# A change to a kernel

A Trainium2 kernel in Tile. Each change is traced through the code before it is run; then its result is given, and at the end why.

## The inputs

From the reference program:

~~~python
D_MODEL = 2048
BATCH = 1
SEQ = 256
DEPTH = 2
GRID_W = 64
HEAD_DIM = 128
N_MIX_HEADS = 12
N_KV_HEADS = 4
N_MEM_HEADS = 4
N_MEM = 256
NA_WIN_H = 8
NA_WIN_W = 16
Q_BLOCK = 128
D_FF = 4 * D_MODEL
ROPE_THETA = 10000.0
EPS = 1e-6
N_MIXERS = 2
N_A_LAYERS = (DEPTH + 1) // N_MIXERS
N_B_LAYERS = DEPTH // N_MIXERS
MIX_WIDTH = N_MIX_HEADS * HEAD_DIM
KV_WIDTH = N_KV_HEADS * HEAD_DIM
MEM_WIDTH = N_MEM_HEADS * HEAD_DIM
A_IN_WIDTH = 3 * MIX_WIDTH + MEM_WIDTH
B_IN_WIDTH = MIX_WIDTH + 2 * KV_WIDTH + MEM_WIDTH
CAT_WIDTH = MIX_WIDTH + MEM_WIDTH
kernel_name = "hybrid_natten_axialgqa_encoder"
_drawn_inputs = setup_inputs
def setup_inputs(seed: int = 0) -> dict:
    key = jax.random.key(seed)
    ks = jax.random.split(key, 16)
    f32 = jnp.float32
    def dense(k, shape, fan_in):
        return jax.random.normal(k, shape, f32) * (fan_in ** -0.5)
    def gain(k, shape):
        return 1.0 + 0.02 * jax.random.normal(k, shape, f32)
    return {
        "x": jax.random.normal(ks[0], (BATCH, SEQ, D_MODEL), f32),
        "mem": jax.random.normal(ks[1], (BATCH, N_MEM, D_MODEL), f32),
        "mem_norm": gain(ks[2], (D_MODEL,)),
        "attn_norm": gain(ks[3], (DEPTH, D_MODEL)),
        "mlp_norm": gain(ks[4], (DEPTH, D_MODEL)),
        "a_w_in": dense(ks[5], (N_A_LAYERS, D_MODEL, A_IN_WIDTH), D_MODEL),
        "a_rpb": 0.1 * jax.random.normal(ks[6], (N_A_LAYERS, N_MIX_HEADS, 2 * NA_WIN_H - 1, 2 * NA_WIN_W - 1), f32),
        "b_w_in": dense(ks[7], (N_B_LAYERS, D_MODEL, B_IN_WIDTH), D_MODEL),
        "b_q_norm": gain(ks[8], (N_B_LAYERS, HEAD_DIM)),
        "b_k_norm": gain(ks[9], (N_B_LAYERS, HEAD_DIM)),
        "w_mem_kv": dense(ks[10], (DEPTH, D_MODEL, 2 * MEM_WIDTH), D_MODEL),
        "w_o": dense(ks[11], (DEPTH, CAT_WIDTH, D_MODEL), CAT_WIDTH),
        "w_up": dense(ks[12], (DEPTH, D_MODEL, D_FF), D_MODEL),
        "w_down": dense(ks[13], (DEPTH, D_FF, D_MODEL), D_FF),
        "final_norm": gain(ks[14], (D_MODEL,)),
    }
def setup_inputs(seed=0):
    import zlib
    import numpy as np
    out = dict(_drawn_inputs(seed))
    spreads = {}
    factors = {'mem_norm': 8.0,
     'attn_norm': 7.34,
     'a_rpb': 3.061,
     'b_q_norm': 8.0,
     'b_k_norm': 8.0,
     'final_norm': 2.789}
    for name, (base, spread) in spreads.items():
        noise = np.random.default_rng([zlib.crc32(name.encode()), seed]).standard_normal(out[name].shape)
        drawn = base * np.exp(spread * noise) if base else spread * noise
        out[name] = __import__('jax').numpy.asarray(drawn.astype(out[name].dtype))
    for name, factor in factors.items():
        out[name] = (out[name] * factor).astype(out[name].dtype)
    return out
~~~

## The kernel

This version passes the check below. Lines that stand in the diff are not repeated here, as marked.

~~~python
import math
from contextlib import ExitStack
import numpy as np
import concourse.bass as bass
import concourse.tile as tile
from concourse import mybir
from concourse._compat import with_exitstack
F32 = mybir.dt.float32
F32R = mybir.dt.float32r
AF = mybir.ActivationFunctionType
ALU = mybir.AluOpType
AX = mybir.AxisListType
P = 128
D = 2048
SEQ = 256
NT = SEQ // P
KT = D // P
DFF = 8192
HD = 128
NH = 12
NKV = 4
NMH = 4
GRID_W = 64
WIN_H, WIN_W = 8, 16
ROWS = SEQ // GRID_W
THETA = 10000.0
EPS = 1e-6
SCALE = HD**-0.5
CH = 2048
HALF = CH // 2
# ... lines 31 to 48 stand in the diff
    const = ctx.enter_context(tc.tile_pool(name="const", bufs=1))
    wpool = ctx.enter_context(tc.tile_pool(name="wpool", bufs=1))
# ... lines 51 to 76 stand in the diff
    pending: list = []
    LOOK = 3
    def prep_to(n):
        while state["prep"] < min(n, 2 * len(plan)):
            i = state["prep"]
# ... lines 82 to 94 stand in the diff
        pending.append((state["tick"] + n, fn, args))
    def tick():
        state["tick"] += 1
        while True:
            due = [x for x in pending if x[0] <= state["tick"]]
            if not due:
# ... lines 101 to 151 stand in the diff
    def rstd_of(ss, n, name):
        w = ss.shape[-1]
        v = small.tile([P, w], F32, tag="rs_v", name=f"{name}_v")
        nc.vector.tensor_scalar(v, ss, 1.0 / n, EPS, op0=ALU.mult, op1=ALU.add)
        r = small.tile([P, w], F32, tag="rs_r", name=f"{name}_r")
        nc.gpsimd.tensor_tensor(r, v, mhalf[:, :w], op=ALU.pow)
        return r
    def transposed(dst, srcs, ks, which):
        for a in range(0, len(ks), 2):
            pt = ps_att.tile([P, 2, SEQ], F32, tag="att", name="pt_n")
            for b, k in enumerate(ks[a : a + 2]):
# ... lines 163 to 184 stand in the diff
        s = work.tile([P, SEQ], F32, tag="sum_s", name=f"{name}_s")
        nc.vector.tensor_tensor(s, ps[:, :SEQ], a, op=ALU.add)
        return s
    def attend(qT, kT, v, head, cat, bias=None, gap=1):
# ... lines 189 to 195 stand in the diff
        if bias is not None:
            over = bass.AP(tensor=bias.tensor, offset=bias.offset,
                           ap=[bias.ap[0], [2 * GRID_W, NT], [1, SEQ]])
            nc.vector.scalar_tensor_tensor(sc, sc_ps, SCALE, over, op0=ALU.mult, op1=ALU.add)
            nc.vector.tensor_reduce(nm, sc, axis=AX.X, op=ALU.max, negate=True)
            src, scale = sc, 1.0
        else:
            mx = small.tile([P, NT], F32, tag="mx", name="mx")
            nc.vector.tensor_reduce(mx, sc_ps, axis=AX.X, op=ALU.max)
            nc.vector.tensor_scalar(nm, mx, -SCALE, None, op0=ALU.mult)
            src, scale = sc_ps, SCALE
        for s in range(NT):
            nc.scalar.activation(sc[:, s, :], src[:, s, :], AF.Exp, bias=nm[:, s : s + 1], scale=scale,
                                 accum_out=sm[:, s : s + 1])
        rs = small.tile([P, NT], F32, tag="rs", name="rs")
        nc.vector.reciprocal(rs, sm)
        for s in range(NT):
            nc.vector.tensor_scalar(sc[:, s, :], sc[:, s, :], rs[:, s : s + 1], None, op0=ALU.mult)
        later(gap, attend2, sc, v, head, cat, gap)
    def attend2(sc, v, head, cat, gap):
        pt = ps_att.tile([P, NT, SEQ], F32, tag="att", name="pt_a")
        for s in range(NT):
# ... lines 218 to 294 stand in the diff
        for hd in range(g * GH, (g + 1) * GH):
            add_s(t["w_aq"][hd], get("nT"), a_q_done(hd))
# ... lines 297 to 304 stand in the diff
        s = small.tile([P, NT], F32, tag="ss0", name="ss_t")
        nc.vector.tensor_reduce(s, ssq[which], axis=AX.X, op=ALU.add)
        return s
    def o_done(layer, nb):
        def f(w):
            which = 2 * layer
            for i in range(NT):
                hs = h[:, i, nb * 512 : (nb + 1) * 512]
                nc.vector.tensor_tensor(hs, w.ps[i], hs, op=ALU.add)
                sum_squares(which, i, nb)
            if nb == 0:
                box["hT"] = big.tile([P, KT, 512], F32R, tag="big", name=f"hT{layer}")
            later(1, transposed, box["hT"], [h[:, i, :] for i in range(NT)],
                  list(range(nb * 4, nb * 4 + 4)), (G_M0, G_M1)[layer])
            if nb == 3:
                def inv():
                    v = small.tile([P, NT], F32, tag="rs_v", name="mlp_v")
                    nc.vector.tensor_scalar(v, total(which), 1.0 / D, EPS, op0=ALU.mult, op1=ALU.add)
                    box["inv"] = keep.tile([P, NT], F32, tag="inv", name="inv")
                    nc.vector.reciprocal(box["inv"], v)
                later(2, inv)
        return f
    def up_done(layer, part, m):
        def f(w):
            if m == 0 and part == 0:
                box["h1"] = big.tile([P, KT, 512], F32R, tag="big", name=f"h1_{layer}")
            h1 = box["h1"]
            s = summed(w.ps, "up")
# ... lines 333 to 339 stand in the diff
                hs = h[:, i, nb * 512 : (nb + 1) * 512]
                nc.vector.scalar_tensor_tensor(hs, w.ps[i], box["inv"][:, i : i + 1], hs,
                                               op0=ALU.mult, op1=ALU.add)
# ... lines 343 to 383 stand in the diff
            for b in range(2):
# ... lines 385 to 393 stand in the diff
            nc.scalar.activation(y.rearrange("p a b -> p (a b)"), w.ps[i], AF.Copy, scale=box["rstd"][:, i : i + 1])
            y2 = work.tile([P, 4, HD], F32, tag="b_y2", name="b_y2")
            nc.scalar.activation(y2, y, AF.Square)
            ss = small.tile([P, 4], F32, tag="b_ss", name="b_ss")
            nc.vector.tensor_reduce(ss, y2, axis=AX.X, op=ALU.add)
            r = rstd_of(ss, HD, "b_r")
            nc.vector.tensor_tensor(y, y, r[:, :, None].to_broadcast([P, 4, HD]), op=ALU.mult)
            o = work.tile([P, 4, HD], F32, tag="b_o", bufs=3, name="b_o")
            nc.vector.tensor_tensor(o, y, cg[:, i, None, :].to_broadcast([P, 4, HD]), op=ALU.mult)
            yv = y.rearrange("p h (a b c) -> p h a b c", a=2, b=2)
            y2v = y2.rearrange("p h (a b c) -> p h a b c", a=2, b=2)
            sv = sg[:, i, :].rearrange("p (a b c) -> p a b c", a=2, b=2)
            for a in range(2):
                for b in range(2):
                    nc.vector.tensor_tensor(y2v[:, :, a, b, :], yv[:, :, a, 1 - b, :],
                                            sv[:, None, a, b, :].to_broadcast([P, 4, 32]), op=ALU.mult)
            nc.vector.tensor_tensor(o, o, y2, op=ALU.add)
# ... lines 411 to 436 stand in the diff
        for i in range(NT):
# ... lines 438 to 467 stand in the diff
def m_chunks(w):
# ... lines 469 to 474 stand in the diff
    nh = rpb.shape[0]
    cols = np.arange(GRID_W)
    c0 = np.clip(cols - WIN_W // 2, 0, GRID_W - WIN_W)
    inside = (cols[None, :] >= c0[:, None]) & (cols[None, :] < c0[:, None] + WIN_W)
    dc = np.clip(cols[None, :] - cols[:, None] + WIN_W - 1, 0, 2 * WIN_W - 2)
    res = np.full((nh, 2, GRID_W, BJ, GRID_W), MASKED, np.float32)
    for r in range(2):
        for j in range(BJ):
            dr = j + ROWS + 1 - r
            res[:, r, :, j, :] = np.where(inside[None], rpb[:, dr][:, dc], np.float32(MASKED))
    return res.reshape(nh, P, BJ * GRID_W)
def rope_angles():
    tok = np.arange(SEQ)
    half = HD // 2
    inv = np.power(np.float32(THETA), -np.arange(0, half, 2, dtype=np.float32) / np.float32(half)).astype(np.float32)
    row = (tok // GRID_W).astype(np.float32)[:, None] * inv
    col = (tok % GRID_W).astype(np.float32)[:, None] * inv
    ang = np.concatenate([row, row, col, col], axis=1)
    sign = np.repeat(np.array([-1, 1, -1, 1], np.float32), half // 2)
    return np.cos(ang).astype(np.float32), (np.sin(ang) * sign).astype(np.float32)
def kernel(**inputs):
    import concourse.bacc as _bacc
    from concourse.bass_utils import run_bass_kernel_spmd as _run
    a = {k: np.asarray(v) for k, v in inputs.items()}
    a_in, b_in = a["a_w_in"][0], a["b_w_in"][0]
    mix, memw = NH * HD, NMH * HD
    cos, sin = rope_angles()
    def by_tile(x):
# ... lines 503 to 516 stand in the diff
        "w_aq": s_chunks(a_in[:, :mix]),
        "w_ak": s_chunks(a_in[:, mix : 2 * mix]),
        "w_av": m_chunks(a_in[:, 2 * mix : 3 * mix]),
        "w_aqm": s_chunks(a_in[:, 3 * mix :]),
        "w_b": m_chunks(b_in),
    }
    for i in range(2):
        arrays[f"w_km{i}"] = s_chunks(a["w_mem_kv"][i][:, :memw])
        arrays[f"w_vm{i}"] = m_chunks(a["w_mem_kv"][i][:, memw:])
        arrays[f"w_o{i}"] = m_chunks(a["w_o"][i])
        arrays[f"w_up{i}"] = s_chunks(a["w_up"][i])
        arrays[f"w_down{i}"] = m_chunks(a["w_down"][i])
    nc = _bacc.Bacc("TRN2", target_bir_lowering=False, num_devices=1)
    t = {
        n: nc.dram_tensor(f"in_{n}", v.shape, mybir.dt.from_np(v.dtype), kind="ExternalInput").ap()
        for n, v in arrays.items()
    }
    out = nc.dram_tensor("out_0", (SEQ, D), F32, kind="ExternalOutput").ap()
    with tile.TileContext(nc) as tc:
        encoder_kernel(tc, t, out)
    r = _run(nc, [{f"in_{n}": v for n, v in arrays.items()}], core_ids=[0])
    return r.results[0]["out_0"].reshape(1, SEQ, D)
~~~

## The check

Each version is built for the chip and then run in the instruction-level simulator with its race detector on. The run must end, and the outputs must be finite and agree with the reference within bounds. A version can fail by a data race, a semaphore race, a deadlock, NaN or inf, wrong values, a read of memory that it has not written, or a refusal by the build. The simulator fills memory that was never written with NaN and refuses most reads of bytes that still belong to an earlier tile. Tile gives a tile its slot at its first write; tiles of one tag take their slots in the order in which the code first writes them, while other ready work may be reordered; a deadlock over slots is found when the kernel is built. The race detector takes semaphore waits and drains, with what follows from them, as order. Queue order serves between TensorE's matmuls and transposes, except in the row-tile case below; on another engine it does not order a compute instruction's write after an earlier compute instruction's read, whatever the distance. It also counts as data races, when nothing orders them, two engines on one PSUM bank and 32-partition quadrant, reads included; two matmuls from different row tiles of one tiling mode into one bank and quadrant; and two Pool instructions in which different Q7 cores both read or both write the same 16 partitions, the cores being counted from each operand's start partition. A wait on an engine's compute instruction covers its earlier compute instructions. Most reads of SBUF or PSUM bytes last written under another tensor's name are refused, padding included.

## Change 1, to the kernel above

~~~diff
--- before.py
+++ after.py
@@ -31,18 +31,18 @@
 PARTS = 4
 MASKED = -1e30
 C_ID = 0
-C_G = C_ID + P
-C_COS = C_G + 5 * KT
+C_COS = C_ID + P
 C_SIN = C_COS + NT * HD
 C_QN = C_SIN + NT * HD
 C_KN = C_QN + HD
 C_END = C_KN + HD
+XW = KT * SEQ
 G_MEM, G_A0, G_A1, G_M0, G_M1 = range(5)
 BJ = ROWS + 2
 class Work:
-    def __init__(self, kind, src, acts, first, last, start, done):
+    def __init__(self, kind, src, acts, first, begins, last, start, done):
         self.kind, self.src, self.acts = kind, src, acts
-        self.first, self.last, self.start, self.done = first, last, start, done
+        self.first, self.begins, self.last, self.start, self.done = first, begins, last, start, done
 @with_exitstack
 def encoder_kernel(ctx: ExitStack, tc: tile.TileContext, t: dict, out: bass.AP):
     nc = tc.nc
@@ -51,26 +51,23 @@
     big = ctx.enter_context(tc.tile_pool(name="big", bufs=2))
     keep = ctx.enter_context(tc.tile_pool(name="keep", bufs=1))
     work = ctx.enter_context(tc.tile_pool(name="work", bufs=2))
-    small = ctx.enter_context(tc.tile_pool(name="small", bufs=4))
+    small = ctx.enter_context(tc.tile_pool(name="small", bufs=3))
     ps_acc = ctx.enter_context(tc.tile_pool(name="ps_acc", bufs=4, space=bass.MemoryType.PSUM))
     ps_att = ctx.enter_context(tc.tile_pool(name="ps_att", bufs=4, space=bass.MemoryType.PSUM))
-    mem_raw = []
-    for i in range(NT):
-        m = wpool.tile([P, CH], F32, tag="raw", bufs=3, name=f"mem{i}")
-        nc.sync.dma_start(m, t["mem"][i * P : (i + 1) * P, :])
-        mem_raw.append(m)
+    gains = const.tile([P, 5 * KT], F32, name="gains")
+    nc.scalar.dma_start(gains, t["gains"])
+    h = keep.tile([P, NT, D], F32, name="h")
+    mem0 = h.rearrange("p a b -> p (a b)")
+    for j in range(8):
+        nc.scalar.dma_start(mem0[:, j * 512 : (j + 1) * 512], t["memT"][:, j * 512 : (j + 1) * 512])
     cst = const.tile([P, C_END], F32, name="cst")
-    nc.scalar.dma_start(cst, t["cst"])
-    h = keep.tile([P, NT, D], F32, name="h")
-    for i in range(NT):
-        nc.scalar.dma_start(h[:, i, :], t["x"][i * P : (i + 1) * P, :])
     ident = cst[:, C_ID : C_ID + P]
+    ones = work.tile([P, P], F32, tag="pT", name="ones")
+    nc.gpsimd.memset(ones, 1.0)
     mhalf = const.tile([P, 8], F32, name="mhalf")
-    nc.vector.memset(mhalf, -0.5)
-    sq = const.tile([P, 512], F32, name="sq")
+    nc.gpsimd.memset(mhalf, -0.5)
     def gain(which, k):
-        c = C_G + which * KT + k
-        return cst[:, c : c + 1]
+        return gains[:, which * KT + k : which * KT + k + 1]
     plan: list[Work] = []
     halves = []
     state = {"prep": 0, "tick": 0}
@@ -82,13 +79,18 @@
             c, hf = divmod(i, 2)
             if hf == 0:
                 raw = wpool.tile([P, CH], F32, tag="raw", bufs=3, name=f"raw{c}")
-                nc.sync.dma_start(raw, plan[c].src)
+                step = 512 if c == 0 else CH
+                for a in range(0, CH, step):
+                    nc.sync.dma_start(raw[:, a : a + step], plan[c].src[:, a : a + step])
                 state["raw"] = raw
             r = state["raw"][:, hf * HALF : (hf + 1) * HALF]
             hi = wpool.tile([P, HALF], F32R, tag="hi", bufs=4, name=f"hi{i}")
-            nc.scalar.activation(hi, r, AF.Copy)
             lo = wpool.tile([P, HALF], F32R, tag="lo", bufs=4, name=f"lo{i}")
-            nc.vector.tensor_tensor(lo, r, hi.bitcast(F32), op=ALU.subtract)
+            step = 512 if c == 0 else HALF
+            for a in range(0, HALF, step):
+                nc.scalar.activation(hi[:, a : a + step], r[:, a : a + step], AF.Copy)
+                nc.vector.tensor_tensor(lo[:, a : a + step], r[:, a : a + step],
+                                        hi[:, a : a + step].bitcast(F32), op=ALU.subtract)
             halves.append((hi, lo))
             state["prep"] += 1
     def later(n, fn, *args):
@@ -101,51 +103,63 @@
                 return
             pending.remove(due[0])
             due[0][1](*due[0][2])
+    def m_products(w, hf, i, hi, lo):
+        acts = w.acts()
+        for j in range(2):
+            k = w.first + hf * 2 + j
+            s = slice(j * 512, (j + 1) * 512)
+            ah = acts[:, k, i * P : (i + 1) * P]
+            al = acts[:, k, SEQ + i * P : SEQ + (i + 1) * P]
+            st, sp = w.begins and hf == 0 and j == 0, w.last and hf == 1 and j == 1
+            nc.tensor.matmul(w.ps[i], ah, hi[:, s], start=st, stop=False)
+            nc.tensor.matmul(w.ps[i], ah, lo[:, s], start=False, stop=False)
+            nc.tensor.matmul(w.ps[i], al, hi[:, s], start=False, stop=sp)
+    def s_products(w, hf, hi, lo):
+        acts, ps = w.acts(), w.ps
+        for j in range(KT // 2):
+            k = hf * (KT // 2) + j
+            s = slice(j * P, (j + 1) * P)
+            nc.tensor.matmul(ps, hi[:, s], acts[:, k, :], start=k == 0, stop=False)
+            nc.tensor.matmul(ps[:, SEQ:], lo[:, s], acts[:, k, :SEQ], start=False, stop=k == KT - 1)
     def run_plan():
         n = 0
-        for c, w in enumerate(plan):
+        for w in plan[:-2]:
             if w.start is not None:
                 w.start(w)
-            acts = w.acts()
             for hf in range(2):
                 prep_to(n + LOOK)
                 hi, lo = halves[n]
                 halves[n] = None
                 if w.kind == "S":
-                    ps = w.ps
-                    for j in range(KT // 2):
-                        k = hf * (KT // 2) + j
-                        s = slice(j * P, (j + 1) * P)
-                        nc.tensor.matmul(ps, hi[:, s], acts[:, k, :], start=k == 0, stop=False)
-                        nc.tensor.matmul(ps[:, SEQ:], lo[:, s], acts[:, k, :SEQ],
-                                         start=False, stop=k == KT - 1)
+                    s_products(w, hf, hi, lo)
                 else:
-                    for j in range(2):
-                        k = w.first + hf * 2 + j
-                        s = slice(j * 512, (j + 1) * 512)
-                        st, sp = k == 0, k == KT - 1
-                        for i in range(NT):
-                            ah = acts[:, k, i * P : (i + 1) * P]
-                            al = acts[:, k, SEQ + i * P : SEQ + (i + 1) * P]
-                            nc.tensor.matmul(w.ps[i], ah, hi[:, s], start=st, stop=False)
-                            nc.tensor.matmul(w.ps[i], ah, lo[:, s], start=False, stop=False)
-                            nc.tensor.matmul(w.ps[i], al, hi[:, s], start=False, stop=sp)
+                    for i in range(NT):
+                        m_products(w, hf, i, hi, lo)
                 n += 1
                 if hf == 1 and w.last:
                     w.done(w)
                 tick()
+        for i in range(NT):
+            for c, w in enumerate(plan[-2:]):
+                w.start(w)
+                for hf in range(2):
+                    m = n + 2 * c + hf
+                    prep_to(m + LOOK)
+                    m_products(w, hf, i, *halves[m])
+            plan[-1].done(plan[-1], i)
+            tick()
     def add_s(src, acts, done):
         def start(w):
             w.ps = ps_acc.tile([P, 512], F32, tag="acc", name="ps_s")
-        plan.append(Work("S", src, acts, 0, True, start, done))
-    def add_m(srcs, acts, done):
+        plan.append(Work("S", src, acts, 0, True, True, start, done))
+    def add_m(srcs, acts, done, order=(0, 1, 2, 3)):
         box = {}
-        for c, src in enumerate(srcs):
-            def start(w, c=c):
-                if c == 0:
+        for n, c in enumerate(order):
+            def start(w, n=n):
+                if n == 0:
                     box["ps"] = [ps_acc.tile([P, 512], F32, tag="acc", name="ps_m") for _ in range(NT)]
                 w.ps = box["ps"]
-            plan.append(Work("M", src, acts, c * 4, c == len(srcs) - 1, start, done))
+            plan.append(Work("M", srcs[c], acts, c * 4, n == 0, n == len(order) - 1, start, done))
     def split(dst_hi, dst_lo, src):
         nc.scalar.activation(dst_hi, src, AF.Copy)
         nc.vector.tensor_tensor(dst_lo, src, dst_hi.bitcast(F32), op=ALU.subtract)
@@ -163,22 +177,19 @@
                 for i in range(NT):
                     nc.tensor.transpose(pt[:, b, i * P : (i + 1) * P], srcs[i][:, k * P : (k + 1) * P], ident)
             for b, k in enumerate(ks[a : a + 2]):
-                g = gain(which, k)
-                nc.scalar.activation(dst[:, k, :SEQ], pt[:, b, :], AF.Copy, scale=g)
-                nc.vector.scalar_tensor_tensor(dst[:, k, SEQ:], pt[:, b, :], g, dst[:, k, :SEQ].bitcast(F32),
-                                               op0=ALU.mult, op1=ALU.subtract)
-    def normed(rows, which, name):
-        dst = big.tile([P, KT, 512], F32R, tag="big", name=name)
-        ss = small.tile([P, NT], F32, tag="ss0", name=f"{name}_ss")
-        ys = []
-        for i in range(NT):
-            y = wpool.tile([P, CH], F32, tag="raw", bufs=3, name=f"{name}_y{i}")
-            nc.scalar.activation(y, rows[i], AF.Square, accum_out=ss[:, i : i + 1])
-            r = rstd_of(ss[:, i : i + 1], D, name)
-            nc.vector.tensor_scalar(y, rows[i], r, None, op0=ALU.mult)
-            ys.append(y)
-        transposed(dst, ys, list(range(KT)), which)
-        return dst
+                split_pair(dst, pt[:, b, :], which, k)
+    def split_pair(dst, src, which, k):
+        g = gain(which, k)
+        nc.scalar.activation(dst[:, k, :SEQ], src, AF.Copy, scale=g)
+        nc.vector.scalar_tensor_tensor(dst[:, k, SEQ:], src, g, dst[:, k, :SEQ].bitcast(F32),
+                                       op0=ALU.mult, op1=ALU.subtract)
+    def along_free(r, res):
+        dg = work.tile([P, NT, P], F32, tag="sc", bufs=3, name="diag")
+        for i in range(NT):
+            nc.vector.tensor_scalar(dg[:, i, :], ident, r[:, i : i + 1], None, op0=ALU.mult)
+        pt = ps_att.tile([P, 512], F32, tag="att", name="pt_r")
+        nc.tensor.matmul(pt[:, :SEQ], ones, dg.rearrange("p a b -> p (a b)"), start=True, stop=True)
+        nc.vector.tensor_copy(res, pt[:, :SEQ])
     def summed(ps, name):
         a = work.tile([P, SEQ], F32, tag="sum_a", name=f"{name}_a")
         nc.scalar.activation(a, ps[:, SEQ:], AF.Copy)
@@ -189,7 +200,10 @@
         sc_ps = ps_att.tile([P, NT, SEQ], F32, tag="att", name="sc_ps")
         for s in range(NT):
             i = NT - 1 - s
-            nc.tensor.matmul(sc_ps[:, s, :], qT[:, i * P : (i + 1) * P], kT, start=True, stop=True)
+            qh, ql = qT[:, i * P : (i + 1) * P], qT[:, SEQ + i * P : SEQ + (i + 1) * P]
+            nc.tensor.matmul(sc_ps[:, s, :], qh, kT[:, :SEQ], start=True, stop=False)
+            nc.tensor.matmul(sc_ps[:, s, :], qh, kT[:, SEQ:], start=False, stop=False)
+            nc.tensor.matmul(sc_ps[:, s, :], ql, kT[:, :SEQ], start=False, stop=True)
         sc = work.tile([P, NT, SEQ], F32, tag="sc", bufs=3, name="sc")
         nm = small.tile([P, NT], F32, tag="nm", name="nm")
         sm = small.tile([P, NT], F32, tag="sm", name="sm")
@@ -218,77 +232,135 @@
             i = NT - 1 - s
             for k in range(NT):
                 nc.tensor.transpose(pt[:, k, i * P : (i + 1) * P], sc[:, s, k * P : (k + 1) * P], ident)
-        pT = work.tile([P, NT, SEQ], F32, tag="pT", name="pT")
-        nc.scalar.activation(pT, pt, AF.Copy)
+        pT = work.tile([P, 2, NT, SEQ], F32R, tag="pT", name="pT")
+        split(pT[:, 0], pT[:, 1], pt)
         later(gap, attend3, pT, v, head, cat)
     def attend3(pT, v, head, cat):
         av = ps_att.tile([P, 512], F32, tag="att", name="av")
         for k in range(NT):
-            nc.tensor.matmul(av[:, :SEQ], v(k), pT[:, k, :], start=k == 0, stop=k == NT - 1)
+            nc.tensor.matmul(av[:, :SEQ], v(0, k), pT[:, 0, k, :], start=k == 0, stop=False)
+            nc.tensor.matmul(av[:, :SEQ], v(0, k), pT[:, 1, k, :], start=False, stop=False)
+            nc.tensor.matmul(av[:, :SEQ], v(1, k), pT[:, 0, k, :], start=False, stop=k == NT - 1)
         split(cat[:, head, :SEQ], cat[:, head, SEQ:], av[:, :SEQ])
     box: dict = {}
-    km = [keep.tile([P, NMH, SEQ], F32, tag=f"km{i}", name=f"km{i}") for i in range(2)]
-    vm = [keep.tile([P, NT, NMH * HD], F32, tag=f"vm{i}", name=f"vm{i}") for i in range(2)]
-    def km_done(layer, hd):
-        def f(w):
-            s = summed(w.ps, "km")
-            nc.vector.tensor_copy(km[layer][:, hd, :], s)
-        return f
-    def vm_done(layer):
-        def f(w):
-            for i in range(NT):
-                nc.scalar.activation(vm[layer][:, i, :], w.ps[i], AF.Copy)
-        return f
+    ssq = [keep.tile([P, NT, 4], F32, name=f"ssq{i}") for i in range(4)]
     def get(name):
         return lambda: box[name]
-    for layer in range(2):
+    def keys(name):
+        return keep.tile([P, NMH, 512], F32R, tag="keys", name=name)
+    def values(pool, tag, name):
+        return pool.tile([P, 2, NT, 512], F32R, tag=tag, name=name)
+    def head_of(v, hd):
+        return lambda part, kt: v[:, part, kt, hd * HD : (hd + 1) * HD]
+    def put_values(v, ps, scale=None):
+        for i in range(NT):
+            if scale is None:
+                split(v[:, 0, i, :], v[:, 1, i, :], ps[i])
+            else:
+                r = scale[:, i : i + 1]
+                nc.scalar.activation(v[:, 0, i, :], ps[i], AF.Copy, scale=r)
+                nc.vector.scalar_tensor_tensor(v[:, 1, i, :], ps[i], r, v[:, 0, i, :].bitcast(F32),
+                                               op0=ALU.mult, op1=ALU.subtract)
+    def km_done(layer, hd):
+        def f(w):
+            if layer == 0:
+                later((5, 4, 2, 1)[hd], put, w)
+            else:
+                put(w)
+        def put(w):
+            if hd == 0:
+                box["km"] = keys("km")
+            s = summed(w.ps, "km")
+            nc.vector.tensor_tensor(s, s, box["mem_row"], op=ALU.mult)
+            split(box["km"][:, hd, :SEQ], box["km"][:, hd, SEQ:], s)
+        return f
+    def vm_done(w):
+        box["vm"] = values(keep, "values", "vm")
+        put_values(box["vm"], w.ps, box["mem_col"])
+    def add_mem(layer):
         for hd in range(NMH):
             add_s(t[f"w_km{layer}"][hd], get("memT"), km_done(layer, hd))
-        add_m([t[f"w_vm{layer}"][c] for c in range(4)], get("memT"), vm_done(layer))
-        if layer == 0:
-            prev = plan[-1].done
-            def x_norm(w, prev=prev):
-                prev(w)
-                box["nT"] = normed([h[:, i, :] for i in range(NT)], G_A0, "nT0")
-            plan[-1].done = x_norm
+        add_m([t[f"w_vm{layer}"][c] for c in range(4)], get("memT"), vm_done)
+    mem_sq = work.tile([P, 512], F32, tag="b_o", bufs=3, name="mem_sq")
+    def mem_squares(j):
+        m = mem0[:, j * 512 : (j + 1) * 512]
+        if j == 0:
+            nc.scalar.activation(mem_sq, m, AF.Square)
+        else:
+            y = work.tile([P, 512], F32, tag="b_y", name="mem_y")
+            nc.scalar.activation(y, m, AF.Square)
+            nc.vector.tensor_tensor(mem_sq, mem_sq, y, op=ALU.add)
+    def mem_stats():
+        pt = ps_att.tile([P, 512], F32, tag="att", name="pt_m")
+        for i in range(NT):
+            for b in range(2):
+                nc.tensor.matmul(pt[:, i : i + 1], mem_sq[:, b * SEQ + i * P : b * SEQ + (i + 1) * P], ones[:, :1],
+                                 start=b == 0, stop=b == 1)
+        box["mem_col"] = keep.tile([P, NT], F32, name="mem_col")
+        nc.vector.tensor_copy(box["mem_col"], rstd_of(pt[:, :NT], D, "mem"))
+        box["mem_row"] = keep.tile([P, SEQ], F32, name="mem_row")
+        along_free(box["mem_col"], box["mem_row"])
+    def mem_again(j):
+        if j == 0:
+            box["memT"] = big.tile([P, KT, 512], F32R, tag="big", name="memT1")
+        m = work.tile([P, 2, SEQ], F32, tag="sc", bufs=3, name="mem_p")
+        nc.sync.dma_start(m, t["memT"][:, j * 512 : (j + 1) * 512].rearrange("p (a b) -> p a b", a=2))
+        for b in range(2):
+            split_pair(box["memT"], m[:, b, :], G_MEM, 2 * j + b)
+    def x_load():
+        for i in range(NT):
+            nc.sync.dma_start(h[:, i, :], t["x"][i * P : (i + 1) * P, :])
+        box["xT"] = []
+        for a in range(2):
+            y = work.tile([P, 8, SEQ], F32, tag="l4", name="xT")
+            nc.sync.dma_start(y.rearrange("p a b -> p (a b)"), t["xT"][:, a * XW // 2 : (a + 1) * XW // 2])
+            box["xT"].append(y)
+    def x_stats():
+        ss = small.tile([P, NT], F32, tag="ss0", name="x_ss")
+        for i in range(NT):
+            for b in range(4):
+                sq = work.tile([P, 512], F32, tag="b_y2", name="sq")
+                nc.scalar.activation(sq, h[:, i, b * 512 : (b + 1) * 512], AF.Square, accum_out=ssq[0][:, i, b : b + 1])
+        nc.vector.tensor_reduce(ss, ssq[0], axis=AX.X, op=ALU.add)
+        box["x_row"] = work.tile([P, SEQ], F32, tag="b_o", bufs=3, name="x_row")
+        along_free(rstd_of(ss, D, "x"), box["x_row"])
+        box["nT"] = big.tile([P, KT, 512], F32R, tag="big", name="nT0")
+    def x_norm(j):
+        for k in (2 * j, 2 * j + 1):
+            y = box["xT"][k // 8][:, k % 8, :]
+            nc.vector.tensor_tensor(y, y, box["x_row"], op=ALU.mult)
+            split_pair(box["nT"], y, G_A0, k)
+    add_mem(0)
     GH = 4
     def a_v_done(g):
         def f(w):
-            v = work.tile([P, NT, GH * HD], F32, tag="l4", name="va")
-            for i in range(NT):
-                nc.scalar.activation(v[:, i, :], w.ps[i], AF.Copy)
-            box["v", g] = v
+            box["v", g] = values(work, "l4", "va")
+            put_values(box["v", g], w.ps)
         return f
     def a_q_done(hd):
         def f(w):
-            q = work.tile([P, SEQ], F32, tag="b_y", name="qT")
-            a = work.tile([P, SEQ], F32, tag="sum_a", name="q_a")
-            nc.scalar.activation(a, w.ps[:, SEQ:], AF.Copy)
-            nc.vector.tensor_tensor(q, w.ps[:, :SEQ], a, op=ALU.add)
+            q = work.tile([P, 512], F32R, tag="b_y", name="qT")
+            s = summed(w.ps, "q")
+            split(q[:, :SEQ], q[:, SEQ:], s)
             box["q", hd] = q
         return f
     def a_k_done(hd):
         def f(w):
-            k = work.tile([P, SEQ], F32, tag="b_y2", name="kT")
-            a = work.tile([P, SEQ], F32, tag="sum_a", name="k_a")
-            nc.scalar.activation(a, w.ps[:, SEQ:], AF.Copy)
-            nc.vector.tensor_tensor(k, w.ps[:, :SEQ], a, op=ALU.add)
+            k = work.tile([P, 512], F32R, tag="b_y2", name="kT")
+            s = summed(w.ps, "k")
+            split(k[:, :SEQ], k[:, SEQ:], s)
             if hd == 0:
                 box["cat"] = big.tile([P, KT, 512], F32R, tag="big", name="cat0")
             b = work.tile([P, BJ * GRID_W], F32, tag="b_o", bufs=3, name="bias")
             nc.sync.dma_start(b, t["bias"][hd])
-            v = box["v", hd // GH]
-            later(1, attend, box.pop(("q", hd)), k,
-                  lambda kt: v[:, kt, (hd % GH) * HD : (hd % GH + 1) * HD], hd, box["cat"], b)
+            later(1, attend, box.pop(("q", hd)), k, head_of(box["v", hd // GH], hd % GH), hd, box["cat"], b)
         return f
     def a_qm_done(hd):
         def f(w):
-            q = work.tile([P, SEQ], F32, tag="b_y", name="qmT")
-            a = work.tile([P, SEQ], F32, tag="sum_a", name="q_a")
-            nc.scalar.activation(a, w.ps[:, SEQ:], AF.Copy)
-            nc.vector.tensor_tensor(q, w.ps[:, :SEQ], a, op=ALU.add)
-            later(1, attend, q, km[0][:, hd, :],
-                  lambda kt: vm[0][:, kt, hd * HD : (hd + 1) * HD], NH + hd, box["cat"])
+            q = work.tile([P, 512], F32R, tag="b_y", name="qmT")
+            s = summed(w.ps, "qm")
+            split(q[:, :SEQ], q[:, SEQ:], s)
+            later(1, attend, q, box["km"][:, hd, :], head_of(box["vm"], hd), NH + hd, box["cat"])
         return f
     for g in range(NH // GH):
         add_m([t["w_av"][g * 4 + c] for c in range(4)], get("nT"), a_v_done(g))
@@ -297,8 +369,8 @@
             add_s(t["w_ak"][hd], get("nT"), a_k_done(hd))
     for hd in range(NMH):
         add_s(t["w_aqm"][hd], get("nT"), a_qm_done(hd))
-    ssq = [keep.tile([P, NT, 4], F32, name=f"ssq{i}") for i in range(4)]
     def sum_squares(which, i, nb):
+        sq = work.tile([P, 512], F32, tag="b_y2", name="sq")
         nc.scalar.activation(sq, h[:, i, nb * 512 : (nb + 1) * 512], AF.Square,
                              accum_out=ssq[which][:, i, nb : nb + 1])
     def total(which):
@@ -333,7 +405,20 @@
             r = work.tile([P, SEQ], F32, tag="pT", name="relu2")
             nc.vector.scalar_tensor_tensor(r, s, 0.0, s, op0=ALU.max, op1=ALU.mult)
             split(h1[:, m, :SEQ], h1[:, m, SEQ:], r)
-        return f
+            if part == PARTS - 1 and m == KT - 1:
+                if layer == 0:
+                    for j in range(8):
+                        later(2 + 3 * j, mem_again, j)
+                else:
+                    later(2, load_gf)
+        return f
+    def load_gf():
+        box["gf"] = big.tile([P, D], F32, tag="big", name="gf")
+        nc.sync.dma_start(box["gf"], bass.AP(tensor=t["gf"].tensor, offset=t["gf"].offset, ap=[[0, P], [1, D]]))
+    def times_gf(nb):
+        s = slice(nb * 512, (nb + 1) * 512)
+        for i in range(NT):
+            nc.vector.tensor_tensor(h[:, i, s], h[:, i, s], box["gf"][:, s], op=ALU.mult)
     def down_done(layer, part, nb):
         def f(w):
             for i in range(NT):
@@ -343,41 +428,60 @@
             if part == PARTS - 1:
                 for i in range(NT):
                     sum_squares(2 * layer + 1, i, nb)
-                if layer == 0:
-                    if nb == 0:
+                if layer == 1:
+                    later(1, times_gf, nb)
+                elif nb == 3:
+                    def f2():
                         box["nT"] = big.tile([P, KT, 512], F32R, tag="big", name="nT1")
-                    later(1, transposed, box["nT"], [h[:, i, :] for i in range(NT)],
-                          list(range(nb * 4, nb * 4 + 4)), G_A1)
-                    if nb == 3:
-                        def f2():
-                            box["rstd"] = keep.tile([P, NT], F32, name="rstd1")
-                            nc.vector.tensor_copy(box["rstd"], rstd_of(total(1), D, "n1"))
-                        later(2, f2)
-        return f
+                        box["rstd"] = keep.tile([P, NT], F32, name="rstd1")
+                        nc.vector.tensor_copy(box["rstd"], rstd_of(total(1), D, "n1"))
+                    later(1, f2)
+                    for b in range(4):
+                        later(2 + 2 * b, lambda b=b: transposed(box["nT"], [h[:, i, :] for i in range(NT)],
+                                                                list(range(b * 4, b * 4 + 4)), G_A1))
+        return f
+    def finish(w, i):
+        last = slice(D - 512, D)
+        hs = h[:, i, last]
+        nc.vector.scalar_tensor_tensor(hs, w.ps[i], box["inv"][:, i : i + 1], hs, op0=ALU.mult, op1=ALU.add)
+        sum_squares(3, i, 3)
+        s = small.tile([P, 1], F32, tag="ss0", name="ss_f")
+        nc.vector.tensor_reduce(s, ssq[3][:, i, :], axis=AX.X, op=ALU.add)
+        r = rstd_of(s, D, "fin")
+        nc.vector.scalar_tensor_tensor(hs, hs, r, box["gf"][:, last], op0=ALU.mult, op1=ALU.mult)
+        for a in range(3):
+            p = h[:, i, a * 512 : (a + 1) * 512]
+            if a == 2:
+                nc.vector.tensor_scalar(p, p, r, None, op0=ALU.mult)
+            else:
+                nc.scalar.activation(p, p, AF.Copy, scale=r)
+        for a in (0, 3, 2, 1):
+            c = slice(a * 512, (a + 1) * 512)
+            (nc.sync if a > 1 else nc.scalar).dma_start(out[i * P : (i + 1) * P, c], h[:, i, c])
     def add_tail(layer):
         for nb in range(4):
-            add_m([t[f"w_o{layer}"][nb * 4 + c] for c in range(4)], get("cat"), o_done(layer, nb))
+            add_m([t[f"w_o{layer}"][nb * 4 + c] for c in range(4)], get("cat"), o_done(layer, nb),
+                  (3, 0, 1, 2) if layer == 1 and nb == 0 else (0, 1, 2, 3))
         for part in range(PARTS):
             for m in range(KT):
                 add_s(t[f"w_up{layer}"][part * KT + m], get("hT"), up_done(layer, part, m))
             for nb in range(4):
                 add_m([t[f"w_down{layer}"][(part * 4 + nb) * 4 + c] for c in range(4)], get("h1"),
-                      down_done(layer, part, nb))
+                      finish if layer == 1 and part == PARTS - 1 and nb == 3 else down_done(layer, part, nb))
     add_tail(0)
-    def rope_tables():
-        for name, c in (("q", C_QN), ("k", C_KN)):
-            g = cst[:, c : c + HD]
-            cg = keep.tile([P, NT, HD], F32, name=f"cos_{name}")
-            sg = keep.tile([P, NT, HD], F32, name=f"sin_{name}")
-            gs = g.rearrange("p (a b c) -> p a b c", a=2, b=2)
-            for i in range(NT):
-                nc.vector.tensor_tensor(cg[:, i, :], cst[:, C_COS + i * HD : C_COS + (i + 1) * HD], g, op=ALU.mult)
-                s = cst[:, C_SIN + i * HD : C_SIN + (i + 1) * HD].rearrange("p (a b c) -> p a b c", a=2, b=2)
-                d = sg[:, i, :].rearrange("p (a b c) -> p a b c", a=2, b=2)
-                for b in range(2):
-                    nc.vector.tensor_tensor(d[:, :, b, :], s[:, :, b, :], gs[:, :, 1 - b, :], op=ALU.mult)
-            box["rope", name] = (cg, sg)
-    later(4, rope_tables)
+    def rope_tables(name, c):
+        g = cst[:, c : c + HD]
+        cg = keep.tile([P, NT, HD], F32, tag="cos", name=f"cos_{name}")
+        sg = keep.tile([P, NT, HD], F32, tag="sin", name=f"sin_{name}")
+        gs = g.rearrange("p (a b c) -> p a b c", a=2, b=2)
+        for i in range(NT):
+            nc.vector.tensor_tensor(cg[:, i, :], cst[:, C_COS + i * HD : C_COS + (i + 1) * HD], g, op=ALU.mult)
+            s = cst[:, C_SIN + i * HD : C_SIN + (i + 1) * HD].rearrange("p (a b c) -> p a b c", a=2, b=2)
+            d = sg[:, i, :].rearrange("p (a b c) -> p a b c", a=2, b=2)
+            for b in range(2):
+                nc.vector.tensor_tensor(d[:, :, b, :], s[:, :, b, :], gs[:, :, 1 - b, :], op=ALU.mult)
+        box["rope"] = (cg, sg)
+    later(20, rope_tables, "k", C_KN)
     def heads_T(src, nh, dst):
         for a in range(0, nh, 2):
             pt = ps_att.tile([P, 2, SEQ], F32, tag="att", name="pt_h")
@@ -385,9 +489,9 @@
                 for i in range(NT):
                     nc.tensor.transpose(pt[:, b, i * P : (i + 1) * P],
                                         src[i][:, (a + b) * HD : (a + b + 1) * HD], ident)
-            nc.scalar.activation(dst[:, a : a + 2, :], pt, AF.Copy)
-    def normed_heads(w, kind):
-        cg, sg = box["rope", kind]
+            split(dst[:, a : a + 2, :SEQ], dst[:, a : a + 2, SEQ:], pt)
+    def normed_heads(w):
+        cg, sg = box["rope"]
         outs = []
         for i in range(NT):
             y = work.tile([P, 4, HD], F32, tag="b_y", name="b_y")
@@ -411,26 +515,23 @@
             outs.append(o.rearrange("p a b -> p (a b)"))
         return outs
     def b_k_done(w):
-        outs = normed_heads(w, "k")
-        box["kT"] = keep.tile([P, NKV, SEQ], F32, tag="km0", name="kT1")
+        outs = normed_heads(w)
+        box["kT"] = keys("kT1")
         later(1, heads_T, outs, NKV, box["kT"])
+        later(3, rope_tables, "q", C_QN)
     def b_v_done(w):
-        v = keep.tile([P, NT, NKV * HD], F32, tag="vm0", name="vb")
-        for i in range(NT):
-            nc.scalar.activation(v[:, i, :], w.ps[i], AF.Copy, scale=box["rstd"][:, i : i + 1])
-        box["vb"] = v
+        box["vb"] = values(keep, "values", "vb")
+        put_values(box["vb"], w.ps, box["rstd"])
     def b_q_done(blk):
         def f(w):
-            outs = normed_heads(w, "q")
-            qT = work.tile([P, 4, SEQ], F32, tag="l4", name="qT1")
-            if blk == 0:
-                box["cat"] = big.tile([P, KT, 512], F32R, tag="big", name="cat1")
+            outs = normed_heads(w)
+            qT = work.tile([P, 4, 512], F32R, tag="l4", name="qT1")
             later(2, heads_T, outs, 4, qT)
             for j in range(4):
                 hd = blk * 4 + j
                 kv = hd // (NH // NKV)
-                later(3 + j, attend, qT[:, j, :], box["kT"][:, kv, :],
-                      lambda kt, kv=kv: box["vb"][:, kt, kv * HD : (kv + 1) * HD], hd, box["cat"])
+                later(3 + (j if blk < 2 else j // 2), attend, qT[:, j, :], box["kT"][:, kv, :],
+                      head_of(box["vb"], kv), hd, box["cat"])
         return f
     def b_qm_done(w):
         outs = []
@@ -438,30 +539,41 @@
             y = work.tile([P, 4, HD], F32, tag="b_y", name="b_ym").rearrange("p a b -> p (a b)")
             nc.scalar.activation(y, w.ps[i], AF.Copy, scale=box["rstd"][:, i : i + 1])
             outs.append(y)
-        qT = work.tile([P, 4, SEQ], F32, tag="l4", name="qmT1")
+        qT = work.tile([P, 4, 512], F32R, tag="l4", name="qmT1")
+        box["cat"] = big.tile([P, KT, 512], F32R, tag="big", name="cat1")
         def go():
             heads_T(outs, NMH, qT)
             for j in range(NMH):
-                later(1 if j < 2 else 2, attend, qT[:, j, :], km[1][:, j, :],
-                      lambda kt, j=j: vm[1][:, kt, j * HD : (j + 1) * HD], NH + j, box["cat"])
+                later(1 if j < 2 else 2, attend, qT[:, j, :], box["km"][:, j, :],
+                      head_of(box["vm"], j), NH + j, box["cat"])
         later(1, go)
     def blocks(nb):
         return [t["w_b"][nb * 4 + c] for c in range(4)]
+    add_mem(1)
+    add_m(blocks(5), get("nT"), b_qm_done)
     add_m(blocks(3), get("nT"), b_k_done)
     add_m(blocks(4), get("nT"), b_v_done)
     for blk in range(3):
         add_m(blocks(blk), get("nT"), b_q_done(blk))
-    add_m(blocks(5), get("nT"), b_qm_done)
     add_tail(1)
-    box["memT"] = normed(mem_raw, G_MEM, "memT")
+    box["memT"] = big.tile([P, KT, 512], F32R, tag="big", name="memT0")
+    for j in range(8):
+        if j == 1:
+            prep_to(1)
+        if j == 4:
+            prep_to(2)
+        for k in (2 * j, 2 * j + 1):
+            split_pair(box["memT"], mem0[:, k * SEQ : (k + 1) * SEQ], G_MEM, k)
+    for j in range(8):
+        later(1 + j // 2, mem_squares, j)
+    later(2, lambda: nc.sync.dma_start(cst, t["cst"]))
+    later(5, mem_stats)
+    later(5, x_load)
+    later(8, x_stats)
+    for j in range(8):
+        later(9 + j // 2, x_norm, j)
     run_plan()
     assert not pending, pending
-    gf = wpool.tile([P, CH], F32, tag="raw", bufs=3, name="gf")
-    nc.sync.dma_start(gf, bass.AP(tensor=t["gf"].tensor, offset=t["gf"].offset, ap=[[0, P], [1, D]]))
-    r = rstd_of(total(3), D, "fin")
-    for i in range(NT):
-        nc.vector.scalar_tensor_tensor(h[:, i, :], h[:, i, :], r[:, i : i + 1], gf, op0=ALU.mult, op1=ALU.mult)
-        nc.sync.dma_start(out[i * P : (i + 1) * P, :], h[:, i, :])
 def s_chunks(w):
     n = w.shape[1] // P
     return np.ascontiguousarray(w.reshape(KT, P, n, P).transpose(2, 1, 0, 3)).reshape(n, P, CH)
@@ -469,6 +581,8 @@
     k, n = w.shape
     x = w.reshape(k // D, 4, 4, P, n // 512, 512).transpose(0, 4, 1, 3, 2, 5)
     return np.ascontiguousarray(x).reshape(-1, P, CH)
+def by_feature(x):
+    return np.ascontiguousarray(x.T.reshape(KT, P, SEQ).transpose(1, 0, 2)).reshape(P, XW)
 def columns(v):
     return np.ascontiguousarray(v.reshape(KT, P).T)
 def expanded_bias(rpb):
@@ -503,14 +617,15 @@
         return x.reshape(NT, P, HD).transpose(1, 0, 2).reshape(P, NT * HD)
     cst = np.concatenate(
         [np.eye(P, dtype=np.float32)]
-        + [columns(v) for v in (a["mem_norm"], a["attn_norm"][0], a["attn_norm"][1], a["mlp_norm"][0], a["mlp_norm"][1])]
         + [by_tile(cos), by_tile(sin)]
         + [np.broadcast_to(a[n][0][None, :], (P, HD)) for n in ("b_q_norm", "b_k_norm")],
         axis=1,
     )
     arrays = {
         "x": np.ascontiguousarray(a["x"][0]),
-        "mem": np.ascontiguousarray(a["mem"][0]),
+        "xT": by_feature(a["x"][0]),
+        "memT": by_feature(a["mem"][0]),
+        "gains": np.concatenate([columns(v) for v in (a["mem_norm"], *a["attn_norm"], *a["mlp_norm"])], axis=1),
         "cst": np.ascontiguousarray(cst),
         "gf": np.ascontiguousarray(a["final_norm"]),
         "bias": expanded_bias(a["a_rpb"][0]),
~~~

### Trace

1. Hunks in order.
   - Constants: gains leave `cst`, `C_COS = C_ID + P`, `XW` = 4096, and `Work` gains `begins`.
   - Pools: `small` bufs 4→3. `h` first holds `memT`. `ones` goes under tag `pT`, and `mhalf` moves to Pool.
   - `prep_to`: 512-column pieces for chunk 0.
   - `run_plan`: `m_products`, `s_products`, and a special loop for the last two works. `add_m` takes `order`.
   - `split_pair` and `along_free` are new. `attend` and `attend3` use hi/lo splits.
   - Memory keys and values: tags `keys` and `values`; rstd is folded in afterwards.
   - x: loaded by `x_load`, normalized through `x_row`.
   - Tail: `load_gf`, `times_gf`, `finish`. The rope tables share tags `cos` and `sin`, and `b_qm` moves first.
   - Host: `by_feature`, `gains`.

2. Is the layout consistent? `cst` is 128+256+256+128+128 = 896 columns, in the host's order identity, cos, sin, q, k. `gains` is 5×16 columns ordered mem, a0, a1, m0, m1, as `range(5)` names them. `by_feature` gives [128, 16·256]; `mem0[:, k*SEQ:(k+1)*SEQ]` is feature tile k. `h` holds 2·2048 = 4096 columns. It fits.

3. Space, in bytes per partition, small tiles rounded to 32.
   - const: 320+3584+32 = 3936.
   - wpool: 24576+16384+16384 = 57344.
   - big: 65536.
   - keep: h 16384, keys 8192, values 8192, mem_row 1024, cos and sin 2048, four ssq 128, mem_col, inv and rstd1 96 = 36064.
   - work: pT 8192, sc 6144, sum_a and sum_s 4096, b_y 4096, b_y2 4096, b_o 6144, l4 16384 = 49152.
   - small: 8 tags × 3 × 32 = 768.
   - Sum: 212800. The Trainium skill's SBUF page puts the usable part at about 208 KiB, so few bytes remain. Four `small` buffers would give 213056, too many. With this rounding it fits narrowly.

4. Start-up ticks. `tick()` runs once per half. `mem_squares` run at ticks 1–4, the `cst` DMA is emitted at 2, `mem_stats` at 5, then `x_load` at 5 (later in the list), `x_stats` at 8 and `x_norm` at 9–12. Does `x_load` overwrite memory rows still needed? Every reader of `mem0` (the pre-run `split_pair`s and the squares) is emitted earlier, and Tile orders the DMA write after them. `ident` is first read in `along_free` at 5, after the `cst` write.

5. Do the delayed `put`s starve `ps_acc`? Done of head hd comes at state 2hd+1, so the due ticks are 1+5=6, 3+4=7, 5+2=7, 7+1=8. All follow `mem_row` at 5, and hd 0 creates `box["km"]` first. The four heads hold four banks. The values' two tiles are first written after tick 8, when all puts are emitted. No wait circle there.

6. Arithmetic of the folding. `mem_sq` sums squares over eight 512-column pieces, each two feature tiles. The matmul with `ones[:, :1]` sums partitions, and b = 0, 1 sums the halves, giving token sums in column i. The i=1 start clears bits of the bank; the PSUM page says bits are cleared and data stays, and column 0 is already complete. `along_free` multiplies ones by a diagonal, so every partition gets r per token. Keys are [dim, token] and take `mem_row`; values are [token, dim] and take `mem_col`. Each split product keeps hi·hi, hi·lo, lo·hi. In `attend` each `s` group finishes before the next starts.

7. Tag `big`, two slots: memT0(0), nT0(1), cat0(0), hT0(1), h1_0(0), memT1(1), nT1(0), cat1(1), hT1(0), h1_1(1), gf(0). memT1 waits for the last `up` read of hT0; `mem_again` runs at +2…+23, before the 32 ticks of the last down part end. nT1 follows the last down read of h1_0. Its `transposed` calls come at +2, +4, +6, +8, and nT1 is first read after 16 ticks of `add_mem(1)`. cat1 is first written after `vm1` has finished with memT1. gf follows the last `up` read of hT1. Each previous reader is emitted earlier.

8. Other shared tags. `ones` in `pT` ends with `x_stats`. xT tiles (`l4`) end at tick 12, while va0 is written after tick 16. l4 then runs va0, va1, va2, qmT1, qT1 ×3, each two apart with the earlier attends emitted. `keys`: kT1 is written about 9 ticks after `b_qm` is done, and km1's attends come by +3. `values`: vb at +16, vm1's last read at +5. The q rope tables come three ticks after `normed_heads` used k's, and q's first use is at +16.

9. Can blk 2 deadlock? j=0,1 attend at T+3 and j=2,3 at T+4, ahead of attend2 for 0 and 1. The fourth `sc` needs the slot of the first, freed by transposes emitted later. Those transposes need an `att` bank: sc_ps 0–3 take four, and pt_a 0 takes sc_ps 0's, free after its exp. No dependence on the fourth `sc` exists, so ready work proceeds. At T+5, pT for j=2 needs attend3 of j=0. The banks go pt_a 2, pt_a 3, av 0, av 1: four, so av 0 gets one and frees the pT. The chain ends.

10. Are cat heads written before being read by `w_o1`? With order (3,0,1,2), heads 12–15 come first, written by the early qm block. Heads 8–11 are written by T+6; chunk 2 starts after tick T+7. Heads 4–7 end at T1+8, before blk 2 is done. `begins` moves the start flag to n=0, and `last` to n=3.

11. The special ending. `plan[-2:]` are chunks 2 and 3 of the last `add_m`; `begins` is false, and `start` with n=2,3 only reuses `box["ps"]`. Halves n…n+3 fill the four hi/lo slots, and `prep_to` is capped, so both i passes read live tiles. While `finish` reads bank 0, TensorE writes another tile's bank. `ssq[3]` blocks 0–2 are summed before `times_gf` scales those columns; block 3 is summed before `hs` takes gf. Each output piece is scaled by r once. `pending` is empty, since `times_gf(2)` fires at its own tick.

12. Operand legality. Pool touches only SBUF (`memset`, `pow` on `v`), as the PSUM page requires. Vector instructions have at most one PSUM tensor each. Matmul pairs are both F32R or both F32, and `bitcast` keeps the element size.

13. Weighing. No race, early read or value error came out. The riskiest places are the few spare bytes, helped by `bufs=3`, and the fourth `sc` in blk 2, closed by the free `att` bank. The new overwriting of `h` is closed by the `mem_squares` emitted before `x_load`. The forecast is that the version passes.

Verdict before the run: it passes the check (chance of passing: 87 in 100).

### Result

The version passed the check.

## Why change 1 passed

A near version read memory that it had not written, or went out of bounds:

~~~text
RuntimeError: Attempt to read data for sbuf tensor cat1_9838 (id: 1506) accessed memory that's potentially conflicting with
  - memT1_8665 (line 304, id: 1334)
~~~

From that version to this one:

~~~diff
--- before.py
+++ after.py
@@ -41,7 +41,7 @@
 BJ = ROWS + 2
 class Work:
-    def __init__(self, kind, src, acts, first, last, start, done):
+    def __init__(self, kind, src, acts, first, begins, last, start, done):
         self.kind, self.src, self.acts = kind, src, acts
-        self.first, self.last, self.start, self.done = first, last, start, done
+        self.first, self.begins, self.last, self.start, self.done = first, begins, last, start, done
 @with_exitstack
 def encoder_kernel(ctx: ExitStack, tc: tile.TileContext, t: dict, out: bass.AP):
@@ -111,7 +111,8 @@
             ah = acts[:, k, i * P : (i + 1) * P]
             al = acts[:, k, SEQ + i * P : SEQ + (i + 1) * P]
-            nc.tensor.matmul(w.ps[i], ah, hi[:, s], start=k == 0, stop=False)
+            st, sp = w.begins and hf == 0 and j == 0, w.last and hf == 1 and j == 1
+            nc.tensor.matmul(w.ps[i], ah, hi[:, s], start=st, stop=False)
             nc.tensor.matmul(w.ps[i], ah, lo[:, s], start=False, stop=False)
-            nc.tensor.matmul(w.ps[i], al, hi[:, s], start=False, stop=k == KT - 1)
+            nc.tensor.matmul(w.ps[i], al, hi[:, s], start=False, stop=sp)
     def s_products(w, hf, hi, lo):
         acts, ps = w.acts(), w.ps
@@ -151,13 +152,13 @@
         def start(w):
             w.ps = ps_acc.tile([P, 512], F32, tag="acc", name="ps_s")
-        plan.append(Work("S", src, acts, 0, True, start, done))
-    def add_m(srcs, acts, done):
+        plan.append(Work("S", src, acts, 0, True, True, start, done))
+    def add_m(srcs, acts, done, order=(0, 1, 2, 3)):
         box = {}
-        for c, src in enumerate(srcs):
-            def start(w, c=c):
-                if c == 0:
+        for n, c in enumerate(order):
+            def start(w, n=n):
+                if n == 0:
                     box["ps"] = [ps_acc.tile([P, 512], F32, tag="acc", name="ps_m") for _ in range(NT)]
                 w.ps = box["ps"]
-            plan.append(Work("M", src, acts, c * 4, c == len(srcs) - 1, start, done))
+            plan.append(Work("M", srcs[c], acts, c * 4, n == 0, n == len(order) - 1, start, done))
     def split(dst_hi, dst_lo, src):
         nc.scalar.activation(dst_hi, src, AF.Copy)
@@ -460,5 +461,6 @@
     def add_tail(layer):
         for nb in range(4):
-            add_m([t[f"w_o{layer}"][nb * 4 + c] for c in range(4)], get("cat"), o_done(layer, nb))
+            add_m([t[f"w_o{layer}"][nb * 4 + c] for c in range(4)], get("cat"), o_done(layer, nb),
+                  (3, 0, 1, 2) if layer == 1 and nb == 0 else (0, 1, 2, 3))
         for part in range(PARTS):
             for m in range(KT):
@@ -529,5 +531,5 @@
                 hd = blk * 4 + j
                 kv = hd // (NH // NKV)
-                later(3 + j, attend, qT[:, j, :], box["kT"][:, kv, :],
+                later(3 + (j if blk < 2 else j // 2), attend, qT[:, j, :], box["kT"][:, kv, :],
                       head_of(box["vb"], kv), hd, box["cat"])
         return f
~~~

The easiest place to break is `cat1` at the first `w_o1` block. Tile orders a read only after writes the code has already emitted, so a head that `attend3` has not yet written still shows `memT1`, the earlier tile in that `big` slot. The check refuses such a read, and the near version's message names exactly `cat1` and `memT1`.

Call the tick count S when block 2's `done` runs. Half m of the next product is emitted after tick S+1+m, and `attend3` comes two ticks after `attend`.

In the near version, `later(3 + j, ...)` writes heads 8–11 at S+5, S+6, S+7 and S+8. Order (0, 1, 2, 3) reads heads 8 and 9 after S+5 and heads 10 and 11 after S+6. Head 9 is likely the first refused; the message does not name a head.

The passing version writes them at S+5, S+5, S+6 and S+6 through `j // 2`. `(3, 0, 1, 2)` reads them after S+7 and S+8, and starts with heads 12–15, which the early `b_qm_done` block wrote. By the count either edit alone would suffice (not run). `w.begins` keeps the start flag on the first issued chunk, where `k == 0` would not.

On a chip. No chip run of this version is shown, and a pass in the simulator leaves that open.

The trace in hindsight. The forecast was right. Step 10 decided it: heads 8–11 by T+6 against chunk 2 after T+7, with `begins` moving the start flag. Recounted, both numbers hold, and the near version's message confirms that this was the live risk. Step 13 left this place out of its list of the riskiest, though step 10 had closed it. The pass settles the open doubts on space (212800 bytes of about 208 KiB by step 3's rounding) and on the fourth `sc` in block 2: the build fitted the tiles and found no slot deadlock. The byte rounding in step 3 remains an assumption.

To carry over. When deferred calls write the pieces of a tile in a reused slot, count for each piece the tick that emits its write and the tick that emits its first read; if consumption is reordered, also check that the accumulation start flag follows the first matmul issued.
